# A change to a kernel

A Trainium2 kernel in raw Bass. Each change is traced through the code before it is run; then its result is given, and at the end why.

## The inputs

From the reference program:

~~~python
D_MODEL = 1024
BATCH = 1
SEQ = 128
DEPTH = 2
DEC_BATCH = 1
DEC_SEQ = 256
PAST_LEN = 128
GRID_W = 64
N_EVEN = (DEPTH + 1) // 2
N_ODD = DEPTH // 2
H_A = 4
DK_A = D_MODEL // 16
DV_A = D_MODEL // 8
GK_RANK = 16
GATE_TEMP = 16.0
H_B = 4
DK_B = D_MODEL // 16
DV_B = D_MODEL // 8
CHUNK = 64
REC_SIZES = (H_A * DK_A, H_A * DK_A, H_A * DV_A, H_A * DV_A, H_B * DK_B, H_B * DK_B, H_B * DV_B, H_B * DV_B, 2 * GK_RANK, 4 * H_B)
REC_IN = sum(REC_SIZES)
REC_OUT = H_A * DV_A + H_B * DV_B
HY_ORDER = 2
HY_EMB = 33
HY_BANDS = (HY_EMB - 1) // 2
HY_FFN = 64
HY_TARGET = 1e-2
HY_FAST_PCT = 0.3
HY_SLOW_PCT = 1.5
HY_MAX_DECAY = abs(math.log(HY_TARGET)) / HY_FAST_PCT
HY_MIN_DECAY = abs(math.log(HY_TARGET)) / HY_SLOW_PCT
N_GROUPS = 4
EXP_PER_GROUP = 4
N_EXPERTS = N_GROUPS * EXP_PER_GROUP
TOP_K = 2
D_EXPERT = D_MODEL // 2
N_MOD = 6
POS_THETA = 10000.0
EPS = 1e-6
kernel_name = 'hybrid_prefix_diffusion_gla_mlstm_hyena_hmoe'
~~~

The reference program's inputs, by name, type and shape:

~~~text
x_prompt: float32 [1, 128, 1024]
x_sample: float32 [1, 256, 1024]
state_gla: float32 [1, 1, 2, 4, 64, 128]
state_mlstm_c: float32 [1, 1, 2, 4, 64, 128]
state_mlstm_n: float32 [1, 1, 2, 4, 64]
state_mlstm_m: float32 [1, 1, 2, 4]
c: float32 [1, 1024]
c_ctx: float32 [1024]
norm1_w: float32 [2, 1024]
norm2_w: float32 [2, 1024]
norm_f_w: float32 [1024]
ada_w: float32 [2, 1024, 6144]
ada_b: float32 [2, 6144]
rec_w_in: float32 [1, 1024, 3120]
gla_gk_w: float32 [1, 2, 16, 256]
gla_gk_b: float32 [1, 2, 256]
mlstm_gate_b: float32 [1, 2, 2, 4]
gla_norm_w: float32 [1, 128]
mlstm_norm_w: float32 [1, 128]
rec_w_out: float32 [1, 1024, 1024]
hy_w_in: float32 [1, 1024, 3072]
hy_conv_w: float32 [1, 3, 3072]
hy_f_w1: float32 [1, 33, 64]
hy_f_b1: float32 [1, 64]
hy_f_freq1: float32 [1, 64]
hy_f_w2: float32 [1, 64, 64]
hy_f_b2: float32 [1, 64]
hy_f_freq2: float32 [1, 64]
hy_f_w3: float32 [1, 64, 4096]
hy_f_bias: float32 [1, 2, 1024]
hy_w_out: float32 [1, 1024, 1024]
moe_w_group: float32 [2, 1024, 4]
moe_b_group: float32 [2, 4]
moe_w_router: float32 [2, 1024, 16]
moe_b_router: float32 [2, 16]
moe_w_gate: float32 [2, 16, 1024, 512]
moe_w_up: float32 [2, 16, 1024, 512]
moe_w_down: float32 [2, 16, 512, 1024]
~~~

## The kernel

This version passes the check below. Parts that the changes do not touch are left out, as marked.

~~~python
import math
from contextlib import ExitStack
import numpy as np
import concourse.bass as bass
from concourse import mybir
F32 = mybir.dt.float32
U32 = mybir.dt.uint32
I32 = mybir.dt.int32
ALU = mybir.AluOpType
ACT = mybir.ActivationFunctionType
AX = mybir.AxisListType
P = 128
D = 1024
DC = D // P
LP, LS = 128, 256
T = LP + LS
NT = T // P
# ... lines 18 to 21 left out
NMOD = 6
NG, EPG = 4, 4
NE = NG * EPG
CAP, CAP2 = 96, 64
NTILE = CAP // 32
FIXED = 3
RANKS = NE - FIXED
HALF = RANKS // 2
RANK_AT = [None] * FIXED + [0, 6, 1, 7, 2, 8, 3, 9, 4, 10, 5, 11, 12]
CAPS = [CAP if r is None or r < HALF else CAP2 for r in RANK_AT]
BASES = [p * CAP if r is None else FIXED * CAP + r * CAP - max(r - HALF, 0) * (CAP - CAP2) for p, r in enumerate(RANK_AT)]
ROWS = sum(CAPS)
TILES = [c // 32 for c in CAPS]
# ... lines 35 to 38 left out
DE = D // 2
# ... lines 40 to 46 left out
def tables():
# ... lines 48 to 56 left out
    def half(t, L):
# ... lines 58 to 67 left out
        return np.linspace(np.float32(a), np.float32(b), n, dtype=np.float32)
# ... lines 69 to 86 left out
def build(nc, A, O):
    ctx = ExitStack()
    with ctx:
# ... lines 90 to 92 left out
        def S(name):
            if name not in semaphores:
                semaphores[name] = ctx.enter_context(nc.semaphore(name))
            return semaphores[name]
        ring = sb("ring", [P, RING, SLOT])
        xT = sb("xT", [P, DC, T])
        uT = sb("uT", [P, DC, T])
        tc_ = sb("tab_common", [P, 3 * P + NT + 4 + NE])
        ident, strict, iota = tc_[:, 0:P], tc_[:, P:2 * P], tc_[:, 2 * P:3 * P]
# ... lines 102 to 116 left out
        WORK = 19716
        work = sb("work", [P, WORK])
# ... lines 119 to 126 left out
            def get(self, n, high=False, parts=P):
                if high:
                    a, self.high = self.high, self.high + n
                    assert self.high <= 2 * SLOT, self.high
                    return ring[0:parts, 4:6, :].rearrange("p a b -> p (a b)")[:, a:a + n]
                a, self.at = self.at, self.at + n
                assert self.at <= WORK, self.at
                return work[0:parts, a:a + n]
# ... lines 135 to 137 left out
        def claim(key, bank=None, keep=()):
            if bank is None:
                while turn[0] % 8 in keep:
                    turn[0] += 1
                bank = turn[0] % 8
                turn[0] += 1
            bank_uses[bank] += 1
            jobs[key] = (bank, bank_uses[bank])
            return bank
        bank_full = [S(f"bank{b}_full") for b in range(8)]
        bank_free = [S(f"bank{b}_free") for b in range(8)]
        def bank(key):
            return ps[jobs[key][0]]
        def opened(eng, key):
            b, use = jobs[key]
            if use > 1:
                eng.wait_ge(bank_free[b], use - 1)
        def full(eng, key):
            b, use = jobs[key]
            eng.wait_ge(bank_full[b], use)
        def done(ins, key):
            ins.then_inc(bank_full[jobs[key][0]], 1)
        def free(ins, key):
            ins.then_inc(bank_free[jobs[key][0]], 1)
# ... lines 162 to 220 left out
        for m in range(DC):
            claim(("ro", m), m % 6)
            if m == 2:
                claim("f1", 5)
# ... lines 225 to 230 stand in the diff
            claim(("rtt", l), 1)
            for j in range(NT):
                for hf in range(2):
                    claim(("xt", l, j, hf), (2, 3, 4, 5, 6, 0)[2 * j + hf])
            claim(("pos", l), 7)
            for p in range(NE):
                for h in range(2):
# ... lines 238 to 243 stand in the diff
                    claim((l, p, "HT", i), 2 + par)
                    claim((l, p, "Y", i), 4 + par)
            if l == 0:
# ... lines 247 to 250 left out
                for n, q in enumerate(K_ORDER[0]):
                    claim(("K", 0, q), n)
            for j in range(NT):
                for hf in range(2):
                    if l == 0:
                        claim(("yT", l, j, hf), (0, 1, 2, 3, 6, 7)[2 * j + hf])
                    else:
                        claim(("cb", l, j, hf), 2 * j + hf)
            if l == 0:
                for j in range(NT):
                    claim(("ss", "hy", j), (4, 5, 0)[j])
                for n in range(2 * NT):
                    claim(("filt", 1) + divmod(n, 2), (1, 2, 3, 6, 4, 5)[n])
        claim_moe(0)
# ... lines 265 to 294 left out
        def add_load(key, slot, src, last, wait=None):
# ... lines 296 to 301 left out
        def add_ada(l, j, slot):
            last = ("adam", l, j // 4) if j % 4 == 3 else ("ada_halves", 3 * ADA_PAIRS.index((l, j // 4)) + j % 4 + 1)
# ... lines 304 to 310 left out
        for n, slot in enumerate((4, 5, 0, 1)):
# ... lines 312 to 320 left out
        for j, slot in zip((0, 1, 2, 3, 8, 9, 10, 11), (2, 3, 0, 1) * 2):
# ... lines 322 to 341 left out
        def loaded(eng, key):
            slot, use, _ = loads[key]
# ... lines 344 to 357 left out
        a.at = 0
# ... lines 359 to 368 left out
        amask = [trec[:, 1024:1152].bitcast(U32), trec[:, 1152:1280].bitcast(U32)]
# ... lines 370 to 402 left out
        a.at = 0
        stage = a.get(2 * NT * D)
        utok = a.get(NT * D).rearrange("p (j d) -> p j d", j=NT)
        ug = a.get(2 * D).rearrange("p (u d) -> p u d", u=2)
        a.at = 18436
        lg = a.get(NT * 20).rearrange("p (j c) -> p j c", j=NT)
        R4 = [a.get(NT * 4).rearrange("p (j c) -> p j c", j=NT) for _ in range(12)]
        R1 = [a.get(NT) for _ in range(10)]
        R5 = [a.get(NT * 5).rearrange("p (j c) -> p j c", j=NT) for _ in range(2)]
        R16 = [a.get(NT * 16).rearrange("p (j c) -> p j c", j=NT) for _ in range(4)]
# ... lines 413 to 418 stand in the diff
        diag = a.get(2 * D).rearrange("p (v m n) -> p v m n", v=2, m=DC)
        a.at = 9216
        shift_bc = a.get(2 * D).rearrange("p (v d) -> p v d", v=2)
        a.at = 3072
        wrm = a.get(2 * DC * 32).rearrange("p (v k c) -> p v k c", v=2, k=DC)
        rkey, small, base, step_ = (a.get(NE) for _ in range(4))
        rank = a.get(RANKS)
        above = a.get(RANKS * RANKS).rearrange("p (e f) -> p e f", e=RANKS)
        assert a.at <= 3840
        extra = [uT.rearrange("p k t -> p (k t)")[:, k * D:(k + 1) * D] for k in range(3)] + [work[:, 11264:11264 + D]]
        shift_in = work[:, 2 * NT * D:3 * NT * D].rearrange("p (v d) -> p v d", v=3)
# ... lines 430 to 434 left out
        ysb = b.get(2 * NTILE * 256).rearrange("p (u i n) -> p u i n", u=2, i=NTILE)
        assert b.at <= 2 * NT * D
        b = Arena()
        xov = b.get(D).rearrange("p (k s) -> p k s", k=DC)
# ... lines 439 to 453 stand in the diff
        x1_tok = a.get(NT * D).rearrange("p (j d) -> p j d", j=NT)
        x2T = a.get(DC * T).rearrange("p (k t) -> p k t", k=DC)
        hpm = a.get(6 * 512).rearrange("p (j s n) -> p j s n", j=NT, s=2)
# ... lines 457 to 464 left out
        assert a.at == 18436
# ... lines 466 to 479 left out
        def bc(ap, shape):
            return ap.to_broadcast(shape)
# ... lines 482 to 488 left out
        def u_ready(eng, name, m):
            eng.wait_ge(S("u_chunks"), UMODS.index(name) * DC + m + 1)
        def add_shift(eng, name, m):
            l, part = MODV[name]
            eng.wait_ge(S("xn"), UMODS.index(name) * DC + m + 1)
            for q, (a0, a1) in enumerate(SEQS):
                out, src, b_ = uT[:, m, a0:a1], squares[name][:, m, a0:a1], mod(l, part, m, q)
                ins = eng.activation(out, src, ACT.Identity, bias=b_)
            ins.then_inc(S("u_chunks"), 1)
        def evacuated(eng, key):
            b, use = jobs[key]
            eng.wait_ge(bank_free[b], use)
# ... lines 501 to 507 left out
        def _(sp):
            slot_last = [None] * RING
            def load(item):
                _, slot, src, last, _ = item
# ... lines 512 to 524 left out
            def moe_loads(l):
# ... lines 526 to 529 left out
                def store(p):
                    u, n = p % 2, TILES[p]
                    for i in range(n):
                        evacuated(sp, (l, p, "Y", i))
                    dst = y_dram[BASES[p]:BASES[p] + CAPS[p], :].rearrange("(i t) (q n) -> q t i n", t=32, q=4)
                    for q in range(4):
                        sp.dma_start(dst[q], ysb[32 * q:32 * q + 32, u, 0:n, :]).then_inc(S(f"y{u}_stored"), 16)
# ... lines 537 to 540 left out
                def step(p):
# ... lines 542 to 544 left out
                    full(sp, (l, p, "GU", TILES[p] - 1))
                    load_part(0, e, u)
                    load_part(1, e, u)
                    if p + 3 < NE:
                        full(sp, (l, p, "Y", TILES[p] - 1))
# ... lines 550 to 553 left out
                    store(p)
                def load_extra(e):
                    src = moe_src(l, 2, e)
                    sp.dma_start(uT.rearrange("p k t -> p (k t)").rearrange("p (k n) -> p k n", k=3), src[:, 0:3, :]).then_inc(S("extra_loaded"), 16)
# ... lines 558 to 583 left out
                    slot_last[slot] = l
                for item in ahead[l]:
                    load(item)
# ... lines 587 to 593 stand in the diff
            def overflow_sp(l):
                sp.wait_ge(S("overflow_flag"), l + 1)
                over = sp.value_load(flag[0:1, 0:1], min_val=0, max_val=T + CAP - CAP2)
                with sp.If(over > CAP):
                    sp.nop().then_inc(S(f"over{l}_y_stored"), 16)
                    sp.wait_ge(S(f"over{l}_x_ready"), 1)
                    for c in range(OVF):
                        with sp.Fori(0, NE) as e:
                            n = e + NE * c
                            sp.wait_ge(S(f"over{l}_y_stored"), 16 * n + 16)
                            sp.dma_start(ug[:, 0, :], x_dram[ROWS:, :].rearrange("(e s) d -> e s d", s=P)[e + c * NE]).then_inc(S(f"over{l}_rows"), 16)
# ... lines 605 to 609 left out
                            sp.dma_start(y_dram[ROWS:, :].rearrange("(e s) d -> e s d", s=P)[e + c * NE],
                                         yov).then_inc(S(f"over{l}_y_stored"), 16)
# ... lines 612 to 623 left out
            for j in range(NT):
                sp.wait_ge(S("out_rows"), j + 1)
                dst = O[0][0] if j == 0 else O[1][0, (j - 1) * P:j * P, :]
                sp.dma_start(dst, x_out[:, j, :]).then_inc(S("y_out_stored"), 16)
            sp.wait_ge(S("y_out_stored"), 16 * NT)
        @block.gpsimd
        def _(pool):
# ... lines 631 to 674 left out
            for a0, p_, n in ((0, P, ROWS // P), (ROWS // P * P, ROWS % P, 1)):
                pool.dma_start(x_dram[a0:a0 + p_ * n, :].rearrange("(p a) (h n) -> p (a h) n", p=p_, n=512),
                               bc(zeros[0:p_].unsqueeze(1), [p_, 2 * n, 512])).then_inc(S("x_rows_cleared"), 16)
# ... lines 678 to 689 left out
            for l in range(2):
                for q in range(2):
                    pool.tensor_tensor(shw_in[:, :, 2 * l + q, :], wr[:, :, l, :],
                                       bc(ada[:, l, 3 * DC:4 * DC, q:q + 1], [P, DC, NG + NE]), ALU.mult).then_inc(S("shift_terms"), 1)
# ... lines 694 to 697 left out
            for d in range(2):
# ... lines 699 to 702 left out
                at = (LP - 1, 0)[d]
                pool.wait_ge(S("m_rows"), 1)
                pool.dma_start(O[5][0, 0, d].rearrange("(h o) -> h o", o=1), g36[32 * d:32 * d + 4, 2, at:at + 1]).then_inc(S("states_stored"), 16)
# ... lines 706 to 719 left out
            for a0, _ in SEQS:
# ... lines 721 to 732 left out
            def moe(l):
# ... lines 734 to 736 left out
                for n, j in enumerate(BY_ROWS):
                    pool.wait_ge(S("u_rows"), NT * l + n + 1)
                    for q in range(2):
                        pool.indirect_dma_start(x_dram, bass.IndirectOffsetOnAxis(ap=ridx[:, j, q:q + 1], axis=0),
                                                utok[:, j, :], None).then_inc(S("x_rows_stored"), 16)
                pool.wait_ge(S("x_rows_stored"), 16 * 2 * NT * (l + 1))
                for p in range(1, NE):
                    u, n = p % 2, CAPS[p]
                    if p >= 2:
# ... lines 746 to 757 stand in the diff
                    for n in range(2 * NE * OVF):
                        pool.dma_start(x_dram[ROWS + 64 * n:ROWS + 64 * n + 64, :].rearrange("p (h n) -> p h n", h=2),
                                       bc(zeros[0:64].unsqueeze(1), [64, 2, 512])).then_inc(S(f"over{l}_cleared"), 16)
                    pool.wait_ge(S(f"over{l}_cleared"), 16 * 2 * NE * OVF)
                    for j in range(NT):
                        for q in range(2):
                            pool.indirect_dma_start(x_dram, bass.IndirectOffsetOnAxis(ap=ridx[:, j, q:q + 1], axis=0),
                                                    utok[:, j, :], None).then_inc(S(f"over{l}_scattered"), 16)
# ... lines 766 to 769 left out
                with pool.Else():
                    token_rows(y_dram[0:ROWS, :])
# ... lines 772 to 774 left out
            for st in range(4):
                pool.wait_ge(S("cross"), st + 1)
                pool.tensor_tensor(Pr[:, :, 0, :], Pr[:, :, 0, :], Pi[:, :, 1, :], ALU.subtract).then_inc(S("y_re"), 1)
                pool.wait_ge(S("y_re"), st + 1)
                pool.wait_ge(S("y_im"), st + 1)
                pool.tensor_tensor(Fs[:, 1, :, :], Pr[:, 0, :, :], Pr[:, 1, :, :], ALU.subtract).then_inc(S("z_odd"), 1)
                for q in (4, 5):
                    evacuated(pool, ("F", st, q))
                pool.tensor_tensor(Yp[:, 0, :], Yp[:, 0, :], Yq[:, 1, :], ALU.subtract).then_inc(S("y_prompt"), 1)
# ... lines 784 to 788 left out
            pool.dma_start(gate_bc.rearrange("p v d -> p (v d)"),
# ... lines 790 to 792 left out
            for v in range(2):
                pool.tensor_tensor(gate_bc[:, v, :], gate_bc[:, v, :], nf_bc, ALU.add).then_inc(S("mod_rows_ready"), 1)
# ... lines 795 to 798 left out
        def _(act):
            nchain = [0]
            def chain(ins):
                nchain[0] += 1
                ins.then_inc(S("act_chain"), 1)
                act.wait_ge(S("act_chain"), nchain[0])
# ... lines 805 to 836 left out
            def square_part(name, m):
                x_ready(act, name, m)
                act.activation(squares[name][:, m, :], xT[:, m, :], ACT.Square).then_inc(S("squares"), 1)
# ... lines 840 to 898 left out
            act.copy(atok, bank("mtok")[:, 0:108].rearrange("p (j c) -> p j c", j=NT)).then_inc(S("atok"), 1)
# ... lines 900 to 948 left out
            def first_rows(j):
                act.wait_ge(S(f"token_rows_{j}"), 32)
                act.activation(cmb[:, 0, j, :], cmb[:, 0, j, :], ACT.Copy, scale=R1[4][:, j:j + 1]).then_inc(S("y_first"), 1)
            def moe(l):
# ... lines 953 to 965 left out
                for j in range(NT):
                    for hf in range(2):
                        key = ("xt", l, j, hf)
                        full(act, key)
                        dst = utok[:, j, :].rearrange("p (k m r) -> p m r k", k=DC, m=DC)[:, 4 * hf:4 * hf + 4]
                        free(act.activation(dst, bank(key)[:].rearrange("p (m r k) -> p m r k", m=4, k=DC), ACT.Copy,
                                            scale=R1[6][:, j:j + 1]), key)
                act.wait_ge(S("exp_in"), l + 1)
                act.activation(R5[1], R5[0], ACT.Exp).then_inc(S("exp_out"), 1)
                def rows_in(p):
                    full(act, (l, p, "X", 0))
                    free(act.copy(xg[:, p % 2, 0:4, 0:CAPS[p]],
# ... lines 978 to 981 left out
                def rows_out(p, i):
                    full(act, (l, p, "Y", i))
                    if i == 0 and p // 2 + l:
                        act.wait_ge(S(f"y{p % 2}_stored"), 64 * (p // 2 + l * (NE // 2)))
                    free(act.copy(ysb[:, p % 2, i, :], bank((l, p, "Y", i))[:, 0:256]), (l, p, "Y", i))
                rows_in(0)
                full(act, (l, 0, "X", 1))
                free(act.copy(xg[:, 0, 4:8, 0:CAPS[0]],
                              bank((l, 0, "X", 1))[:, 0:4 * CAP].rearrange("p (k s) -> p k s", k=4)[:, :, 0:CAPS[0]]), (l, 0, "X", 1))
                for i in range(TILES[0]):
                    silu(0, i)
                for i in range(TILES[0] - 1):
                    rows_out(0, i)
                rows_in(1)
                for p in range(1, NE):
                    for i in range(TILES[p]):
# ... lines 998 to 1000 left out
                        else:
                            rows_out(p - 1, TILES[p - 1] - 1)
                        if i == 0 and p < NE - 1:
                            rows_in(p + 1)
                        if i == 1 and l == 1 and p in KEEP_AT:
# ... lines 1006 to 1011 stand in the diff
                with act.If(over > CAP):
                    with act.Fori(0, NE * OVF) as n:
                        act.wait_ge(S(f"over{l}_x"), n + 1)
                        act.copy(xov[:, 0:4, :], ps[0][:].rearrange("p (k s) -> p k s", k=4)).then_inc(S(f"over{l}_xcopy"), 1)
# ... lines 1016 to 1018 left out
                        act.copy(yov[:, 0:512], ps[5][:]).then_inc(S(f"over{l}_ya"), 1)
# ... lines 1020 to 1031 left out
            def root_block(j):
                key, t = ("ss", "hy", j), slice(j * P, (j + 1) * P)
                full(act, key)
                free(act.activation(rstd[:, t], bank(key)[:, 0:P], ACT.Sqrt, bias=eps[:, 0:1], scale=1.0 / D), key)
            for j in range(NT):
                for hf in range(2):
                    evacuated(act, ("yT", 0, j, hf))
                    c, t = slice(4 * hf, 4 * hf + 4), slice(j * P, (j + 1) * P)
                    act.activation(hsq[:, c, t], xT[:, c, t], ACT.Square).then_inc(S("squares"), 1)
# ... lines 1041 to 1043 left out
            for q, (a0, a1) in enumerate(SEQS):
                for m in range(DC):
                    act.wait_ge(S("xn"), (1 + q) * DC + m + 1)
                    ins = act.activation(uT[:, m, a0:a1], hsq[:, m, a0:a1], ACT.Identity, bias=mod(1, 0, m, q))
# ... lines 1048 to 1068 left out
            for j in range(NT):
                act.wait_ge(S("final_rows"), j + 2)
# ... lines 1071 to 1074 left out
        def _(v):
            nchain = [0]
            def chain(ins):
                nchain[0] += 1
                ins.then_inc(S("dve_chain"), 1)
                v.wait_ge(S("dve_chain"), nchain[0])
# ... lines 1081 to 1090 left out
            def ada_cols(l, pair):
                key = ("adac", l, pair)
                at = V_ADA + l * NMOD * DC + 2 * DC * pair
# ... lines 1094 to 1098 left out
            def gains(name):
                l, part = MODV[name]
                evacuated(v, ("adac", l, (part + 1) // 2))
                if name != "rec":
                    v.wait_ge(S("xn"), UMODS.index(name) * DC)
# ... lines 1104 to 1107 left out
                v.wait_ge(S("mA_ready"), UMODS.index(name) + 1)
# ... lines 1109 to 1127 left out
            for m in range(DC):
                v.tensor_tensor(sq[:, m, :], xT[:, m, :], rstd[:], ALU.mult).then_inc(S("xn"), 1)
# ... lines 1130 to 1179 left out
            v.tensor_tensor(gt.rearrange("p m (j t) -> p (m j) t", j=NT), gt.rearrange("p m (j t) -> p (m j) t", j=NT),
                            bc(refs.rearrange("p m j -> p (m j)").unsqueeze(2), [P, 4 * NT, P]),
                            ALU.subtract).then_inc(S("gla_diff"), 1)
# ... lines 1183 to 1205 left out
            v.tensor_tensor(g36[:, 6, :], g36[:, 5, :], g36[:, 3, :], ALU.subtract).then_inc(S("m_rows"), 1)
# ... lines 1207 to 1296 left out
                v.tensor_reduce(rms[:, 0, j, 4:8], osq[:, j, :].rearrange("p (h n) -> p h n", h=H), AX.X, ALU.add).then_inc(S("sums"), 1)
# ... lines 1298 to 1338 left out
            for l in range(2):
                for j in range(NT):
                    at = (2 * l + min(j, 1)) * 20
                    ins = v.tensor_tensor(route_c[:, l, j, :], bank("shw")[:, at:at + 20], b20[:, l, :], ALU.add)
# ... lines 1343 to 1351 left out
            def filter_weights(st):
# ... lines 1353 to 1357 left out
                free(v.tensor_tensor(row, row, bank(("hb", st))[64:65, :], ALU.subtract), ("hb", st))
                chain(v.tensor_tensor(mn, mn, pl_, ALU.subtract))
# ... lines 1360 to 1370 left out
            def first_of(out, vals, tmp, top):
                chain(v.tensor_reduce(top, vals, AX.X, ALU.max))
                chain(v.tensor_tensor(tmp, vals, bc(top.unsqueeze(2), [P, NT, 4]), ALU.is_equal))
                chain(v.tensor_tensor(tmp, tmp, bc(w4.unsqueeze(1), [P, NT, 4]), ALU.mult))
                chain(v.tensor_reduce(R1[9], tmp, AX.X, ALU.max))
                chain(v.tensor_tensor(out, tmp, bc(R1[9].unsqueeze(2), [P, NT, 4]), ALU.is_equal))
            def final_rows():
                ms, rms_, r = R1[6], R1[8], R1[7]
                def scaled(j):
                    v.wait_ge(S("head_rms"), NT + j + 1)
                    chain(v.reciprocal(r[:, j:j + 1], rms_[:, j:j + 1]))
                    v.scalar_tensor_tensor(x_out[:, j, :], x_tok[:, j, :], r[:, j:j + 1], nf_bc, ALU.mult, ALU.mult).then_inc(S("out_rows"), 1)
                v.wait_ge(S("mod_rows_ready"), 6)
                v.wait_ge(S("mod_rows_loaded"), 112)
# ... lines 1385 to 1394 stand in the diff
                        free(v.tensor_tensor(x_out[:, j, half], bank(key)[:], gate_bc[:, min(j, 1), half], ALU.mult), key)
                        evacuated(v, key)
                        ins = v.tensor_tensor(x_tok[:, j, half], x_tok[:, j, half], x_out[:, j, half], ALU.add)
                    ins.then_inc(S("final_rows"), 1)
                    if j:
                        scaled(j - 1)
                scaled(NT - 1)
            def moe(l):
# ... lines 1403 to 1408 left out
                v.reciprocal(R1[6], R1[8]).then_inc(S("token_rstd"), 1)
                v.wait_ge(S("token_rstd"), l + 1)
                logits = bank(("rtt", l))[:, 0:96].rearrange("p (j c) -> p j c", j=NT)[:, :, 0:NG + NE]
                free(v.tensor_tensor(lg, logits, bc(R1[6].unsqueeze(2), [P, NT, NG + NE]), ALU.mult), ("rtt", l))
# ... lines 1413 to 1415 left out
                gmax, m1, m2, esum, w1, w2 = R1[:6]
# ... lines 1417 to 1421 left out
                for p in range(1, FIXED):
                    v.memset(base[:, p:p + 1], float(BASES[p]))
                gl = lg[:, :, 0:NG]
                first_of(goh, gl, tmp, gmax)
                chain(v.tensor_tensor(R5[0][:, :, 0:4], gl, bc(gmax.unsqueeze(2), [P, NT, 4]), ALU.subtract))
                el = lg[:, :, NG:].rearrange("p j (g e) -> p j g e", g=NG)
                t44 = t16.rearrange("p j (g e) -> p j g e", g=NG)
                chain(v.tensor_tensor(t44, el, bc(goh.unsqueeze(3), [P, NT, NG, EPG]), ALU.mult))
# ... lines 1430 to 1433 left out
                v.tensor_tensor(R5[0][:, :, 4:5], m2.unsqueeze(2), m1.unsqueeze(2), ALU.subtract).then_inc(S("exp_in"), 1)
                g4 = goh.unsqueeze(3)
                for oh, dst in ((oh1, o1), (oh2, o2)):
                    chain(v.tensor_tensor(dst.rearrange("p j (g e) -> p j g e", g=NG), bc(g4, [P, NT, NG, EPG]),
                                          bc(oh.unsqueeze(2), [P, NT, NG, EPG]), ALU.mult))
                v.tensor_tensor(mask, o1, o2, ALU.add).then_inc(S("mask"), 1)
                def add_shift_rows(j):
# ... lines 1441 to 1443 left out
                    v.tensor_tensor(utok[:, j, :], utok[:, j, :], shift_bc[:, min(j, 1), :], ALU.add).then_inc(S("u_rows"), 1)
# ... lines 1445 to 1449 left out
                for j in range(NT):
                    ins = v.tensor_scalar(oh0[:, j, :], iota[:, 0:CAP], pl[:, j, 0:1], mask[:, j, 0:1], ALU.is_equal, ALU.mult)
# ... lines 1452 to 1455 left out
                chain(v.scalar_tensor_tensor(rkey, cnt, float(NE), iota[:, 0:NE], ALU.mult, ALU.subtract))
                of, than = rkey[:, FIXED:].unsqueeze(1), rkey[:, FIXED:].unsqueeze(2)
                chain(v.tensor_tensor(above, bc(of, [P, RANKS, RANKS]), bc(than, [P, RANKS, RANKS]), ALU.is_gt))
                chain(v.tensor_reduce(rank, above, AX.X, ALU.add))
                late = above[:, 0, :]
                v.tensor_scalar(small[:, FIXED:], rank, float(HALF), float(CAP - CAP2), ALU.is_ge, ALU.mult)
                v.tensor_scalar(base[:, FIXED:], rank, float(CAP), float(FIXED * CAP), ALU.mult, ALU.add)
                chain(v.tensor_scalar(late, rank, -float(HALF), 0.0, ALU.add, ALU.max))
                chain(v.scalar_tensor_tensor(base[:, FIXED:], late, -float(CAP - CAP2), base[:, FIXED:], ALU.mult, ALU.add))
                chain(v.tensor_tensor(step_, small, base, ALU.subtract))
                chain(v.tensor_tensor(step_, step_, obase, ALU.add))
                chain(v.tensor_tensor(rows, pl, bc(base.unsqueeze(1), [P, NT, NE]), ALU.add))
                chain(v.tensor_tensor(pl, pl, bc(small.unsqueeze(1), [P, NT, NE]), ALU.add))
                chain(v.scalar_tensor_tensor(t16, pl, float(CAP), bc(step_.unsqueeze(1), [P, NT, NE]), ALU.is_ge, ALU.mult))
                chain(v.tensor_tensor(rows, rows, t16, ALU.add))
                for c in range(1, OVF):
                    chain(v.tensor_scalar(t16, pl, float(CAP + c * P), float(NE * P - P), ALU.is_ge, ALU.mult))
                    chain(v.tensor_tensor(rows, rows, t16, ALU.add))
                for q, oh in ((0, o1), (1, o2)):
                    chain(v.tensor_tensor(t16, rows, oh, ALU.mult))
                    chain(v.tensor_reduce(R1[7 + q], t16, AX.X, ALU.add))
                    ins = v.tensor_copy(ridx[:, :, q:q + 1], R1[7 + q].unsqueeze(2))
# ... lines 1478 to 1483 left out
                chain(v.tensor_scalar(w1.unsqueeze(2), e5, 1.0, None, ALU.add))
                chain(v.tensor_tensor(w1, w1, esum, ALU.mult))
                chain(v.reciprocal(w1, w1))
                chain(v.tensor_tensor(w2.unsqueeze(2), w1.unsqueeze(2), e5, ALU.mult))
                rank0, expert = bc(rank[0:1].unsqueeze(1), [1, RANKS, RANKS]), bc(iota[0:1, FIXED:NE].unsqueeze(1), [1, RANKS, RANKS])
                chain(v.tensor_tensor(above[0:1], rank0, bc(iota[0:1, 0:RANKS].unsqueeze(2), [1, RANKS, RANKS]), ALU.is_equal))
                chain(v.tensor_tensor(above[0:1], above[0:1], expert, ALU.mult))
                chain(v.tensor_reduce(rank[0:1], above[0:1], AX.X, ALU.add))
                v.tensor_copy(turns[0:1], rank[0:1]).then_inc(S("turns_known"), 1)
# ... lines 1493 to 1498 stand in the diff
                                       bank((l, p, "X", 1))[:, 0:4 * CAP].rearrange("p (k s) -> p k s", k=4)[:, :, 0:CAPS[p]]), (l, p, "X", 1))
                def hidden(p, i):
                    par = (FIRST[p] + i) % 2
# ... lines 1502 to 1513 left out
                for p in range(1, NE):
                    for i in range(TILES[p]):
                        if i:
                            hidden_t(p, i - 1)
                        else:
                            hidden_t(p - 1, TILES[p - 1] - 1)
# ... lines 1520 to 1522 left out
                hidden_t(NE - 1, TILES[NE - 1] - 1)
# ... lines 1524 to 1527 left out
                with v.If(over > CAP):
                    full(v, (l, NE - 1, "Y", TILES[NE - 1] - 1))
                    with v.Fori(0, NE * OVF) as n:
# ... lines 1531 to 1537 left out
                        v.tensor_copy(yov[:, 512:], ps[6][:]).then_inc(S(f"over{l}_y"), 1)
# ... lines 1539 to 1548 left out
                def combined(j):
                    v.wait_ge(S(f"token_rows_{j}"), 32)
# ... lines 1551 to 1594 left out
            for st, (c, od) in enumerate(STAGES):
                half = slice(c * 512, (c + 1) * 512)
# ... lines 1597 to 1602 left out
                v.tensor_tensor(Pi, Kgh, bc(Fs[:, :, 1:2, :], [P, 2, 2, 512]), ALU.mult).then_inc(S("cross"), 1)
# ... lines 1604 to 1632 left out
        def _(pe):
            def transposes(key, blocks):
                opened(pe, key)
                for at, src in blocks:
                    p, n = src.shape
                    ins = pe.transpose(bank(key)[0:n, at:at + p], src, ident[0:p, 0:p])
                done(ins, key)
            def accumulate(key, out, pairs):
                n = len(pairs)
                for i, (lhsT, rhs) in enumerate(pairs):
                    ins = pe.matmul(out, lhsT, rhs, start=(i == 0), stop=(i == n - 1))
                return ins
# ... lines 1645 to 1905 left out
            def first_taps(st):
                c, od = STAGES[st]
                key, at = ("hb", st), (2 * od + 1) * D + c * 512
                opened(pe, key)
                done(pe.matmul(bank(key)[64:65, :], h2T[0:64, 0:1], w3[0:64, at:at + 512], start=True, stop=True), key)
            def filters(st):
# ... lines 1912 to 1914 left out
                for j in range(NT):
                    for kind in range(2):
                        key = ("filt", st, j, kind)
                        opened(pe, key)
                        at = (2 * od + 1 - kind) * D + c * 512
# ... lines 1920 to 1932 left out
            def moe(l):
# ... lines 1934 to 1967 left out
                def gate_up(p, i, half):
# ... lines 1969 to 1977 left out
                    for k in range(4 * half, 4 * half + 4):
                        for q in range(4):
                            at = k * DE + q * P
# ... lines 1981 to 1990 left out
                def down(p, i):
# ... lines 1992 to 1998 left out
                    opened(pe, key)
# ... lines 2000 to 2004 left out
                    done(ins, key)
                pe.wait_ge(S("first_slots"), l + 1)
                for h in range(2):
                    opened(pe, (l, 0, "X", h))
                for n, j in enumerate(BY_ROWS):
                    pe.wait_ge(S("u_rows"), NT * l + n + 1)
                    for h in range(2):
                        key = (l, 0, "X", h)
                        for q in range(4):
                            k = 4 * h + q
                            ins = pe.matmul(bank(key)[:, q * CAP:(q + 1) * CAP], utok[:, j, k * P:(k + 1) * P], oh0[:, j, :],
                                            start=(n == 0 and q == 0), stop=(n == NT - 1 and q == 3))
                        if n == NT - 1:
                            done(ins, key)
# ... lines 2019 to 2030 left out
                for p in range(1, NE):
                    for i in range(TILES[p]):
                        late = (p, i - 1) if i else (p - 1, TILES[p - 1] - 1)
# ... lines 2034 to 2037 left out
                        if i < 2 and p < NE - 1:
                            rows_t(p + 1, i)
                        if i == 1 and l == 1 and p in KEEP_AT:
# ... lines 2041 to 2046 stand in the diff
                    first_taps(0)
                hidden_t(NE - 1, TILES[NE - 1] - 1)
                down(NE - 1, TILES[NE - 1] - 1)
                pe.wait_ge(S("overflow_flag"), l + 1)
                over = pe.value_load(flag[0:1, 0:1], min_val=0, max_val=T + CAP - CAP2)
                with pe.If(over > CAP):
                    for i in range(TILES[NE - 1]):
                        evacuated(pe, (l, NE - 1, "Y", i))
                    with pe.Fori(0, NE * OVF) as n:
                        pe.wait_ge(S(f"over{l}_rows"), 16 * n + 16)
                        for k in range(DC):
                            ins = pe.transpose(ps[k // 4][:, (k % 4) * P:(k % 4 + 1) * P], ug[:, 0, k * P:(k + 1) * P], ident)
                        ins.then_inc(S(f"over{l}_x"), 1)
                        pe.wait_ge(S(f"over{l}_xcopy"), 2 * n + 2)
                        for kind in range(2):
                            pe.wait_ge(S(f"over{l}_loaded"), 48 * n + 48)
                            w = ring[:, 1 + kind, :].rearrange("p (k n) -> p k n", k=DC)
                            ins = accumulate(None, ps[2 + kind][:], [(xov[:, k, :], w[:, k, :]) for k in range(DC)])
                        ins.then_inc(S(f"over{l}_gu"), 1)
                        pe.wait_ge(S(f"over{l}_h"), n + 1)
                        for k in range(4):
                            ins = pe.transpose(ps[4][:, k * P:(k + 1) * P], hov[:, k * P:(k + 1) * P], ident)
# ... lines 2069 to 2071 left out
                        for q in range(2):
                            ins = accumulate(None, ps[5 + q][:], [(hovT[:, k * P:(k + 1) * P], w[:, k, q * 512:(q + 1) * 512]) for k in range(4)])
# ... lines 2074 to 2078 left out
                def rows_back(j):
                    pe.wait_ge(S("y_sum"), j + 1)
                    for hf in range(2):
                        transposes(("yT", l, j, hf), [(n * P, cmb[:, 0, j, (4 * hf + n) * P:(4 * hf + n + 1) * P]) for n in range(4)])
                def sumsq_block(j):
                    key = ("ss", "hy", j)
                    opened(pe, key)
# ... lines 2086 to 2089 left out
                    done(ins, key)
                if l == 0:
# ... lines 2092 to 2101 left out
                    rows_back(2)
                    for j in range(NT):
                        sumsq_block(j)
# ... lines 2105 to 2117 stand in the diff
                z = zc[:, m % 2, :]
                sample = z[:, P:T].rearrange("p (t h) -> p h t", h=2)
                transposes(("zt", m), [(0, z[:, 0:P]), (P, sample[:, 0, :]), (2 * P, sample[:, 1, :])])
# ... lines 2121 to 2126 left out
            def signal(st):
# ... lines 2128 to 2136 left out
                for q, (tab, j) in enumerate(((CO, 2), (SO, 2), (CE, 1), (SE, 1), (CP, 0), (SP, 0))):
                    key = ("F", st, q)
                    opened(pe, key)
                    done(pe.matmul(bank(key)[:], tab, sig[:, j, :], start=True, stop=True), key)
            even, odd, prompt = (((GRE, Fs[:, 0, 0, :]), (GIE, Fs[:, 0, 1, :])), ((GRO, Fs[:, 1, 0, :]), (GIO, Fs[:, 1, 1, :])),
                                 ((GRP, Yp[:, 0, :]), (GIP, Yp[:, 1, :])))
            def inverse(st):
                od = STAGES[st][1]
                if od == 0:
                    for q, part in ((1, even), (2, odd), (0, prompt)):
                        pe.wait_ge(S(("y_prompt", "z_even", "z_odd")[q]), (2, 1, 1)[q] * (st + 1))
                        key = ("inv", st, q)
                        opened(pe, key)
                        done(accumulate(key, bank(key)[:], part), key)
# ... lines 2151 to 2154 left out
                for q in range(4):
                    key = ("inv", st, q)
                    opened(pe, key)
                    for at, part in ((P, even), (2 * P, odd), (0, prompt)):
                        ins = accumulate(key, bank(key)[:, at:at + P], [(y[:, q * P:(q + 1) * P], tab) for tab, y in part])
                    done(ins, key)
# ... lines 2161 to 2208 left out
~~~

## The check

Each version is built for the chip and then run in the instruction-level simulator with its race detector on. The run must end, and the outputs must be finite and agree with the reference within bounds. A version can fail by a data race, a semaphore race, a deadlock, NaN or inf, wrong values, a read of memory that it has not written, or a refusal by the build. The simulator fills memory that was never written with NaN and refuses most reads of bytes that still belong to an earlier tile. The race detector takes semaphore waits and drains, with what follows from them, as order. Queue order serves between TensorE's matmuls and transposes, except in the row-tile case below; on another engine it does not order a compute instruction's write after an earlier compute instruction's read, whatever the distance. It also counts as data races, when nothing orders them, two engines on one PSUM bank and 32-partition quadrant, reads included; two matmuls from different row tiles of one tiling mode into one bank and quadrant; and two Pool instructions in which different Q7 cores both read or both write the same 16 partitions, the cores being counted from each operand's start partition. A wait on an engine's compute instruction covers its earlier compute instructions. Most reads of SBUF or PSUM bytes last written under another tensor's name are refused, padding included.

## Change 1, to the kernel above

~~~diff
--- before.py
+++ after.py
@@ -225,6 +225,7 @@
             if m == 5:
                 claim("f2", 1)
         KEEP_AT = list(range(8, 14))
+        PICK_AT = [4, 5, 6]
         BY_ROWS = (2, 0, 1)
         K_ORDER = [(4, 5, 0, 1, 2, 3)] + [tuple(range(6))] * 3
         def claim_moe(l):
@@ -238,6 +239,8 @@
                     claim((l, p, "X", h), 6 + h)
                 if l == 1 and p - 1 in KEEP_AT:
                     claim(("xk", KEEP_AT.index(p - 1)), 6)
+                if l == 1 and p - 1 in PICK_AT:
+                    claim(("pick", PICK_AT.index(p - 1)), 6)
                 for i in range(TILES[p]):
                     par = (FIRST[p] + i) % 2
                     claim((l, p, "GU", i), par)
@@ -413,6 +416,8 @@
         mask4, pos4 = (a.get(4 * NE).rearrange("p (j c) -> p j c", j=4) for _ in range(2))
         ridx = a.get(NT * 2).bitcast(U32).rearrange("p (j c) -> p j c", j=NT)
         cmax = a.get(2)
+        gidx = a.get(NT * 2).bitcast(U32).rearrange("p (j c) -> p j c", j=NT)
+        here, wl, slot = (a.get(2 * NT).rearrange("p (q j) -> p q j", q=2) for _ in range(3))
         rts = a.get(2 * P, parts=96)
         oh0 = a.get(NT * CAP).rearrange("p (j s) -> p j s", j=NT)
         a.at = 3840
@@ -439,15 +444,18 @@
         sov = b.get(DE)
         hov = b.get(DE)
         hovT = b.get(DE)
-        yov = b.get(D)
+        yov = utok[:, 0, :]
         assert b.at <= 2 * NT * D
-        x_out = utok
+        x_out = work[:, 0:NT * D].rearrange("p (j d) -> p j d", j=NT)
         x_tok = work[:, 12288:12288 + NT * D].rearrange("p (j d) -> p j d", j=NT)
         gate_bc = work[:, 15360:15360 + 2 * D].rearrange("p (v d) -> p v d", v=2)
         nf_bc = work[:, 17408:17408 + D]
-        mix_w = xT[:, 6:8, :].rearrange("p k t -> p (k t)").rearrange("p (q n) -> p q n", q=2 * NT)
+        mix_w = work[:, 5376:5376 + 2 * NT * P].rearrange("p (q n) -> p q n", q=2 * NT)
+        pick = work[:, 3840:3840 + NT * 2 * P].rearrange("p (j i t) -> p j i t", j=NT, i=2)
+        pick_rows = work[:, 4608:4608 + NT * 2 * P].rearrange("p (j n) -> p j n", j=NT)
         spent = xT.rearrange("p k t -> p (k t)").rearrange("p (j d) -> p j d", j=NT)
         cmb = work[:, 0:2 * NT * D].rearrange("p (c j d) -> p c j d", c=2, j=NT)
+        last_rows = [utok, uT.rearrange("p k t -> p (k t)").rearrange("p (j d) -> p j d", j=NT)]
         a = Arena()
         hsq = work[:, 2 * NT * D:3 * NT * D].rearrange("p (k t) -> p k t", k=DC)
         v_tok = a.get(NT * D).rearrange("p (j d) -> p j d", j=NT)
@@ -587,7 +595,8 @@
                     for n in range(4):
                         sp.dma_start(ring[64:65, 0, n * D:(n + 1) * D], A["hy_f_bias"][0, n // 2:n // 2 + 1, :]).then_inc(S("w3_row_loaded"), 16)
                 store(NE - 2)
-                store(NE - 1)
+                if l == 0:
+                    store(NE - 1)
                 overflow_sp(l)
                 for j in range(NT):
                     sp.wait_ge(S(f"token_rows_{j}"), 32 * (l + 1))
@@ -746,12 +755,14 @@
                         full(pool, (l, p - 2, "X", 1))
                     pool.dma_start(ug[0:n, u, :], x_dram[BASES[p]:BASES[p] + n, :]).then_inc(S(f"rows{u}_loaded"), 16)
                 def token_rows(written):
+                    if l == 1:
+                        pool.wait_ge(S("final_rows"), 1)
                     for u in range(2):
-                        pool.wait_ge(S(f"y{u}_stored"), 4 * 16 * (NE // 2) * (l + 1))
+                        pool.wait_ge(S(f"y{u}_stored"), 4 * 16 * (NE // 2 * (l + 1) - u * l))
                     for j in range(NT):
                         for q in range(2):
-                            pool.indirect_dma_start(cmb[:, q, j, :], None, written,
-                                                    bass.IndirectOffsetOnAxis(ap=ridx[:, j, q:q + 1], axis=0)).then_inc(S(f"token_rows_{j}"), 16)
+                            pool.indirect_dma_start((cmb[:, q, j, :], last_rows[q][:, j, :])[l], None, written,
+                                                    bass.IndirectOffsetOnAxis(ap=(ridx, gidx)[l][:, j, q:q + 1], axis=0)).then_inc(S(f"token_rows_{j}"), 16)
                 pool.wait_ge(S("overflow_flag"), l + 1)
                 over = pool.value_load(flag[0:1, 0:1], min_val=0, max_val=T + CAP - CAP2)
                 with pool.If(over > CAP):
@@ -1006,6 +1017,10 @@
                             n = KEEP_AT.index(p)
                             full(act, ("xk", n))
                             free(act.copy(x_tok[:, n // 2, n % 2 * 512:(n % 2 + 1) * 512], bank(("xk", n))[:]), ("xk", n))
+                        if i == 1 and l == 1 and p in PICK_AT:
+                            n = PICK_AT.index(p)
+                            full(act, ("pick", n))
+                            free(act.copy(pick[:, n, :, :], bank(("pick", n))[:, 0:2 * P].rearrange("p (i t) -> p i t", i=2)), ("pick", n))
                 rows_out(NE - 1, TILES[NE - 1] - 1)
                 act.wait_ge(S("overflow_flag"), l + 1)
                 over = act.value_load(flag[0:1, 0:1], min_val=0, max_val=T + CAP - CAP2)
@@ -1385,10 +1400,6 @@
                 for n in range(2 * NT):
                     evacuated(v, ("xk", n))
                 for j in range(NT):
-                    v.tensor_scalar(mix_w[:, 2 * j, :], ident, R1[4][:, j:j + 1], None, ALU.mult)
-                    ins = v.tensor_scalar(mix_w[:, 2 * j + 1, :], ident, R1[5][:, j:j + 1], None, ALU.mult)
-                ins.then_inc(S("final_rows"), 1)
-                for j in range(NT):
                     for hf in range(2):
                         key, half = ("cb", 1, j, hf), slice(hf * 512, (hf + 1) * 512)
                         full(v, key)
@@ -1493,6 +1504,28 @@
                 chain(v.tensor_tensor(cnt, cnt, small, ALU.add))
                 chain(v.tensor_reduce(cmax[:, 0:1], cnt, AX.X, ALU.max))
                 v.tensor_copy(flag, cmax[:, 0:1]).then_inc(S("overflow_flag"), 1)
+                if l == 1:
+                    at2 = (R1[7], R1[8])
+                    for q in range(2):
+                        chain(v.tensor_scalar(here[:, q, :], at2[q], float(BASES[NE - 1]), None, ALU.is_ge))
+                        chain(v.tensor_scalar(slot[:, q, :], at2[q], float(ROWS), None, ALU.is_ge))
+                        chain(v.tensor_tensor(here[:, q, :], here[:, q, :], slot[:, q, :], ALU.subtract))
+                        chain(v.tensor_tensor(wl[:, q, :], (w1, w2)[q], here[:, q, :], ALU.mult))
+                        chain(v.tensor_tensor((w1, w2)[q], (w1, w2)[q], wl[:, q, :], ALU.subtract))
+                        chain(v.scalar_tensor_tensor(slot[:, q, :], at2[q], -float(BASES[NE - 1]), here[:, q, :], ALU.add, ALU.mult))
+                        chain(v.tensor_tensor(here[:, q, :], at2[q], here[:, q, :], ALU.mult))
+                        chain(v.tensor_tensor(at2[q], at2[q], here[:, q, :], ALU.subtract))
+                        v.tensor_copy(gidx[:, :, q:q + 1], at2[q].unsqueeze(2))
+                    chain(v.tensor_tensor(slot[:, 0, :], slot[:, 0, :], slot[:, 1, :], ALU.add))
+                    chain(v.tensor_tensor(wl[:, 0, :], wl[:, 0, :], wl[:, 1, :], ALU.add))
+                    local = bc(iota[:, 0:2 * 32].rearrange("p (i s) -> p i s", i=2).unsqueeze(2), [P, 2, 4, 32])
+                    for j in range(NT):
+                        v.tensor_scalar(pick_rows[:, j, :].rearrange("p (i q s) -> p i q s", i=2, q=4), local,
+                                        slot[:, 0, j:j + 1], wl[:, 0, j:j + 1], ALU.is_equal, ALU.mult)
+                    for j in range(NT):
+                        v.tensor_scalar(mix_w[:, 2 * j, :], ident, w1[:, j:j + 1], None, ALU.mult)
+                        ins = v.tensor_scalar(mix_w[:, 2 * j + 1, :], ident, w2[:, j:j + 1], None, ALU.mult)
+                    ins.then_inc(S("final_rows"), 1)
                 def rows_in(p):
                     full(v, (l, p, "X", 1))
                     free(v.tensor_copy(xg[:, p % 2, 4:8, 0:CAPS[p]],
@@ -2041,6 +2074,10 @@
                             n = KEEP_AT.index(p)
                             j = n // 2
                             transposes(("xk", n), [(m * P, xT[:, 4 * (n % 2) + m, j * P:(j + 1) * P]) for m in range(4)])
+                        if i == 1 and l == 1 and p in PICK_AT:
+                            n = PICK_AT.index(p)
+                            pe.wait_ge(S("final_rows"), 1)
+                            transposes(("pick", n), [(t * P, pick_rows[:, n, t * P:(t + 1) * P]) for t in range(2)])
                 if l == 0:
                     loaded(pe, "w3")
                     pe.wait_ge(S("sin_out"), 2)
@@ -2105,13 +2142,26 @@
                     filters(1)
                     return
                 if l == 1:
-                    pe.wait_ge(S("final_rows"), 1)
                     for j in range(NT):
+                        evacuated(pe, ("pick", j))
+                    for i in range(2):
+                        evacuated(pe, (l, NE - 1, "Y", i))
+                    for j in range(NT):
+                        for hf in range(2):
+                            key = ("cb", l, j, hf)
+                            opened(pe, key)
+                            for i in range(2):
+                                for q in range(2):
+                                    at = 32 * (2 * hf + q)
+                                    pe.matmul(bank(key)[:, q * 256:(q + 1) * 256], pick[at:at + 32, j, i, :],
+                                              ysb[at:at + 32, (NE - 1) % 2, i, :], start=(i == 0 and q == 0), stop=False)
                         pe.wait_ge(S(f"token_rows_{j}"), 32 * (l + 1))
                         for hf in range(2):
                             key = ("cb", l, j, hf)
-                            opened(pe, key)
-                            done(accumulate(key, bank(key)[:], [(mix_w[:, 2 * j + c, :], cmb[:, c, j, hf * 512:(hf + 1) * 512]) for c in range(2)]), key)
+                            for c in range(2):
+                                ins = pe.matmul(bank(key)[:], mix_w[:, 2 * j + c, :], last_rows[c][:, j, hf * 512:(hf + 1) * 512],
+                                                start=False, stop=(c == 1))
+                            done(ins, key)
             moe(0)
             def zt(m):
                 evacuated(pe, ("z", m))
~~~

### Trace

1. The diff, hunk by hunk, without judgement.
- `PICK_AT = [4, 5, 6]` is added, with claims of `("pick", n)` on bank 6 in `claim_moe(1)`.
- `gidx` (6 words) and `here, wl, slot` (18 words) are added before `rts`.
- `yov` becomes `utok[:, 0, :]`. `x_out` becomes work 0:3072 and `mix_w` work 5376:6144. `pick` takes 3840:4608 and `pick_rows` 4608:5376. `last_rows` is `utok` and `uT`.
- SP: `store(NE - 1)` now runs for l == 0 only.
- Pool: `token_rows` for l == 1 waits on `final_rows`, expects fewer stores, gathers through `gidx`, and writes `last_rows`.
- ACT: evacuates `pick` from bank 6.
- DVE: the `mix_w` writes move out of `final_rows()` into `moe(1)`, with the weight, slot and selection arithmetic.
- PE: transposes `pick_rows`, then builds each `cb` bank from four K=32 matmuls per half and two K=128 matmuls.

2. Space. From 18436: `lg` 60, R4 144, R1 30, R5 30 and R16 192 reach 18892. Adding `mask4, pos4` 128, `ridx` 6 and `cmax` 2 gives 19028. The new names add 24, giving 19052. `rts` 256 and `oh0` 288 end at 19596, which is 120 words (480 bytes) below `WORK = 19716`. It fits.

3. Is `gidx` ready when Pool gathers, given that `overflow_flag` is incremented before `gidx` is computed? Pool's new `pool.wait_ge(S("final_rows"), 1)` precedes the gathers. The increment is on the last `mix_w` write, after all three `gidx` copies and the whole chain. A wait on it covers earlier DVE work. Later increments make `final_rows` 2, 3, 4, and ACT's `j + 2` still matches, because the first increment only moved.

4. Row arithmetic. `BASES[15]` = 288 + 12·96 − 6·32 = 1248; `ROWS` = 288 + 576 + 448 = 1312. So `here` is 1 for rows 1248..1311, which is the 64 slots of place 15. For such a token the weight moves to `wl`, `gidx` becomes 0 and the `mix_w` weight is 0. For other tokens `wl` is 0, so the false match at slot 0 gives a zero. Row 1312 and above stays with the overflow path. A token uses two distinct experts, so adding the two q planes keeps a single slot. The values are right.

5. Store counts. For l == 1, u = 0: 64·16 = 1024; u = 1: 64·(16 − 1) = 960. Seven places with odd p below 15 are stored in layer 1 after eight in layer 0, 15 in all. The count is reachable.

6. The pick path. At p = 4, X(5,0) is claimed on bank 6, then `("pick", 0)`. PE does `rows_t(5, 0)` at i = 0, `rows_t(5, 1)` at i = 1 and then the pick transposes. `opened` waits for ACT's `rows_in(5)`, issued at i = 0. ACT then fills pick at i = 1. p = 5 is the same, and p = 6 is the last. PE's wait on `final_rows` ≥ 1 needs only DVE work that precedes DVE's own place loop, so there is no cycle. The transposed layout places (q s) on partitions and `i` in the block, matching `ysb[32q + s, u, i, :]`.

7. Are the Y rows present? `for i in range(2): evacuated(pe, (l, NE - 1, "Y", i))` waits for ACT's copies into `ysb[:, 1, 0:2, :]`. `TILES[15]` is 2, so every read slot is written. The `evacuated` pick keys cover ACT's writes of `pick`.

8. The K=32 matmuls, with j = 0, hf = 0, key `("cb", 1, 0, 0)`, bank 0.
- i = 0, q = 0: `at` = 0, operands on partitions 0:32, output columns 0:256, all 128 partitions, start=True.
- i = 0, q = 1: `at` = 32, operands on partitions 32:64, output columns 256:512, same bank, all four quadrants, start=False.
- i = 1 repeats `at` = 0 and 32.
For hf = 1 the rows are 64 and 96, in bank 1. The last trip, j = 2, hf = 1, uses rows 64 and 96 in bank 5.

9. Does anything separate the q = 0 and q = 1 matmuls? The Trainium skill's TensorE page takes the row tile from where `lhsT` and `rhs` start in SBUF. At K = 32 these are row tiles 0 and 1 of one mode, which may run together about 4 ns apart. The operands have the same K and M, so the tiling mode is the same. Between the two calls there is no wait, no semaphore and no drain; the only waits, `opened(pe, key)` and the `evacuated` lines, stand before both. Disjoint columns do not help, since the Trainium skill's PSUM page treats one bank and quadrant as the collision unit and reports that writes from different row tiles there collide, with error 1004 at four or more fp32 columns per matmul. Here there are 256 columns. The check itself excludes queue order across row tiles and names this pair as a data race.

10. Could the passing form have had the same structure? The removed `accumulate` used `mix_w[:, ...]` with K = 128, so each cb bank had one row tile. The exposure is new. The same pair also leaves the start=True clear in bank 0 unordered against the q = 1 write that relies on cleared bits.

11. Remaining aliasing. `x_out` at 0:3072 may meet `ysb` while later cb groups read it, and `pick` at 3840 may meet the `diag` region or the second arena. The offset of `ysb` and the uses of `diag` are in lines left out, so this is unresolved. For `uT`, the last PE read of the extra weights is also left out. No verdict rests on these.

12. Weighing. The index, weight, count and handshake checks close. The finding of step 9 is met on every schedule at the first cb group: two K=32 matmuls at row starts 0 and 32 write bank 0 in the same quadrants, unordered. The forecast is a data race reported on PSUM, ahead of any wrong sum.

Verdict before the run: it fails with a data race (chance of passing: 7 in 100).

### Result

The version failed with a data race.

~~~text
PsumBankConflict: PSUM bank conflict (core 0): PE WRITE(ps0) and the earlier PE WRITE(ps0) both use PSUM bank 0, partitions 0-31, and nothing orders them: the earlier instruction is PE instruction #5698 and engine PE is only synchronized with PE instructions through #5697. PSUM collision: two Tensor Engine matmuls from different row tiles (stationary operands at SBUF partitions 0 and 32, tiling mode 32x128) write the same PSUM bank quadrant (partitions 0-127 and 0-127) without ordering. The PE array runs different row tiles of one tiling mode concurrently; on trn2 this is NRT error 1004 (PSUM_COLLISION) at 4 or more fp32 columns per matmul and silently wrong sums at 1-2 columns.
Prior Instruction I-12356 :  PE Matmult wait:S[bank0_free]>=79 out=[dt.float32@ps0_set:[[512, 128], [1, 256]]] in=[dt.float32@work_set+3072:[[19716, 32], [1, 256]], dt.float32@work_set+3840:[[19716, 32], [1, 128]]] start_tensor_calc=True stop_tensor_calc=False tile_size=(32, 128) tile_position=(0, 0) 
Current Instruction I-12357 :  PE Matmult out=[dt.float32@ps0_set+256:[[512, 128], [1, 256]]] in=[dt.float32@work_set+633984:[[19716, 32], [1, 256]], dt.float32@work_set+634752:[[19716, 32], [1, 128]]] start_tensor_calc=False stop_tensor_calc=False tile_size=(32, 128) tile_position=(32, 0) 
~~~

## Trying a fix

Step 9 found it: PE #5698 is `i = 0, q = 0` on partitions 0:32, and I-12357 is `q = 1` on 32:64, both into ps0. Each change between 32-row tiles inside a `cb` bank needs a PE wait or an explicit drain; the second `hf` pair and later `j` repeat the slip.

~~~diff
--- before.py
+++ after.py
@@ -2151,9 +2151,11 @@
                             key = ("cb", l, j, hf)
                             opened(pe, key)
-                            for i in range(2):
-                                for q in range(2):
-                                    at = 32 * (2 * hf + q)
-                                    pe.matmul(bank(key)[:, q * 256:(q + 1) * 256], pick[at:at + 32, j, i, :],
-                                              ysb[at:at + 32, (NE - 1) % 2, i, :], start=(i == 0 and q == 0), stop=False)
+                            for q in range(2):
+                                at = 32 * (2 * hf + q)
+                                for i in range(2):
+                                    ins = pe.matmul(bank(key)[:, q * 256:(q + 1) * 256], pick[at:at + 32, j, i, :],
+                                                    ysb[at:at + 32, (NE - 1) % 2, i, :], start=(i == 0 and q == 0), stop=False)
+                                ins.then_inc(S("pick_tiles"), 1)
+                                pe.wait_ge(S("pick_tiles"), 4 * j + 2 * hf + q + 1)
                         pe.wait_ge(S(f"token_rows_{j}"), 32 * (l + 1))
                         for hf in range(2):
~~~

With `q` outside `i`, each row tile finishes both matmuls before the other starts, and the bank's clear comes first. The waits count 1 to 12 and follow their own increments, so no deadlock. The wait after `q = 1` also orders the K=128 matmuls. One semaphore is added. The gather into `uT` beside the extra weights, whose last use is left out, and the reuse of the `diag` words remain the main risks. Chance of passing: 70 in 100.

The patched version passed the check.

The run passed, so the check accepts the order between the row tiles of each `cb` bank; the patched version was not run on a chip. The patch cures the fault and keeps the selection by `pick`. It gives up any overlap of row tiles between banks too. The six waits after `q = 1` go beyond the reported pair, since the next matmul there uses another bank or the K=128 mode; no run tried the patch without them.

## Why change 1 failed

The deciding rule stands in the message and in the Trainium skill's PSUM page: different row tiles of one tiling mode must not write one bank and quadrant unordered. Before the change, `accumulate` used full 128-row `mix_w` operands, so no `cb` bank met two 32-row tiles. A chip would likely be harmed (not run): the message gives NRT error 1004 at four or more fp32 columns per matmul, and these have 256.

The trace in hindsight. Step 9 decided it, on the operands and bank that step 8 laid out. Step 3 miscounts: it speaks of three `gidx` copies, but the loop `for q in range(2)` makes two; its conclusion stands, since both precede the `final_rows` increment. The recounts of steps 2, 4 and 5 hold: 19596 of 19716 words, `BASES[15]` 1248, `ROWS` 1312, stores 1024 and 960. Step 11 rested on left-out lines. The message settles part of its `ysb` doubt: the half of `ysb` in which the last expert's rows lie starts at work word 3072, just past `x_out` at 0:3072, and ends at 3840, where `pick` begins. The patched version leaves all placements as they were and passed with no report on `diag` or `uT`, so neither doubt showed a fault in this check. Step 10's unordered clear is part of the same fault. In the patched version the `start=True` matmul of each bank belongs to the first row tile, and the wait puts it before the second.

To carry over. When matmuls use only some of the array's rows, as these 32-row ones do, list for each PSUM bank and quadrant the start partitions of the operands that feed it. Two different row tiles of one mode there need an ordering wait or an explicit drain between them, or separate banks or quadrants, even with disjoint columns.
